# A change to a kernel

A Trainium2 kernel in raw Bass. Each change is traced through the code before it is run; then its result is given, and at the end why.

## The inputs

From the reference program:

~~~python
D_MODEL = 1024
BATCH = 1
SEQ = 512
DEPTH = 2
HEAD_DIM = 64
N_HEADS = D_MODEL // HEAD_DIM
N_MIXERS = 4
GROUP_HEADS = N_HEADS // N_MIXERS
GROUP_WIDTH = GROUP_HEADS * HEAD_DIM
D_FF = 4 * D_MODEL
NORM_EPS = 1e-6
Q_BLOCK = 128
NEG_INF = -1e30
FORCE = 1e30
TINY = 1e-30
N_BUCKETS = 32
MAX_DISTANCE = 128
N_BIAS_HEADS = 3 * GROUP_HEADS
MOBA_BLOCK = 256
MOBA_TOPK = 3
MOBA_Q_CHUNK = 64
NSA_KV_DIM = HEAD_DIM
CMP_LEN = 32
CMP_STRIDE = 16
CMP_HIDDEN = 256
SLC_LEN = 64
SLC_TOPN = 4
WINDOW = 512
DIFF_HALF = HEAD_DIM // 2
SPLIT_SIZES = ((GROUP_WIDTH,) * 3
               + (GROUP_WIDTH,) * 3
               + (GROUP_WIDTH,)
               + (NSA_KV_DIM,) * 6
               + (3 * GROUP_HEADS,)
               + (GROUP_WIDTH,) * 3)
D_IN = sum(SPLIT_SIZES)
D_FF_2 = 2816
D_POOL = 256
POOL_WINDOWS = (2, 4, 8, 16)
POOL_GROUP = D_POOL // len(POOL_WINDOWS)
D_CONV = 256
CONV_WIDTH = 3
NA_HEADS = 8
NA_HEAD_DIM = 64
D_NA = NA_HEADS * NA_HEAD_DIM
def setup_inputs(seed=0):
    out = dict(first_inputs(seed))
    for name, value in second_inputs(seed + 1).items():
        if name != "x":
            out[name + "_2"] = value
    return out
def setup_inputs(seed=0):
    import zlib
    import numpy as np
    out = dict(_drawn_inputs(seed))
    spreads = {}
    factors = {'cmp_pos_k': 23.094,
     'cmp_pos_v': 3.044,
     'diff_lambda': 15.2,
     'pool_scale_2': 3.249,
     'rpb_2': 64.0}
    for name, (base, spread) in spreads.items():
        noise = np.random.default_rng([zlib.crc32(name.encode()), seed]).standard_normal(out[name].shape)
        drawn = base * np.exp(spread * noise) if base else spread * noise
        out[name] = jnp.asarray(drawn.astype(out[name].dtype))
    for name, factor in factors.items():
        out[name] = (out[name] * factor).astype(out[name].dtype)
    return out
~~~

## The kernel

This version passes the check below. Parts that the changes do not touch are left out, as marked.

~~~python
import math
from collections import namedtuple
from contextlib import ExitStack
import numpy as np
import concourse.bass as bass
from concourse import mybir
ALU = mybir.AluOpType
ACT = mybir.ActivationFunctionType
AX = mybir.AxisListType
F32 = mybir.dt.float32
F32R = mybir.dt.float32r
P = 128
DEPTH = 2
SEQ = 512
D_MODEL = 1024
NT = SEQ // P
NC = D_MODEL // P
# ... lines 18 to 33 left out
DIFF_HALF = HEAD // 2
ALPHA = (2.0 * DEPTH) ** 0.25
POOL_WINDOWS = (2, 4, 8, 16)
GRID_W = 64
GRID_H = SEQ // GRID_W
NA_HEADS, NA_PAIRS = 8, 4
# ... lines 40 to 50 left out
PART = 8
PARTS1 = D_FF // P // PART
PARTS2 = (8, 8, 6)
assert sum(PARTS2) * P == D_FF2
SLOTS = 4
BLOCKS_AT = 12 * SEQ
PIECE = NC * P
R_ATT, R_OUT = 8, NC // SLOTS
R_UP, R_DOWN = PART // SLOTS, NC // SLOTS
ROUND_OUT = R_ATT
ROUND_MLP = ROUND_OUT + R_OUT
R_PART1 = R_UP + R_DOWN
ROUNDS1 = ROUND_MLP + PARTS1 * R_PART1
R_GU = [2 * n // SLOTS for n in PARTS2]
ROUNDS_FFN = sum(R_GU) + len(PARTS2) * R_DOWN
ROUND_NA = ROUNDS_FFN
NA_PIECES = 3 * NA_PAIRS + 8
ROUND_OUT2 = ROUND_NA + NA_PIECES // SLOTS
ROUND_FFN2 = ROUND_OUT2 + R_OUT
ROUNDS2 = ROUND_FFN2 + ROUNDS_FFN
ROUND_B2 = DEPTH * ROUNDS1
GP_SETUP = NC // 2
GP_MLP = 12 + NC
GP_PART1 = (PART + NC) // 2
GPS1 = GP_MLP + PARTS1 * GP_PART1
GP_FFN = sum(PARTS2) + len(PARTS2) * NC // 2
GP_NA = GP_FFN
GP_OUT2 = GP_NA + NA_PIECES // 2
GP_FFN2 = GP_OUT2 + NC // 2
GPS2 = GP_FFN2 + GP_FFN
GP_B2 = GP_SETUP + DEPTH * GPS1
SPLITS1, SPLITS2 = 1, 4
SPLIT_B2 = DEPTH * SPLITS1 + 1
ST_ATT, ST_MLP = range(2)
# ... lines 85 to 92 stand in the diff
NA_ORDER = ["v0", "q0", "k0"]
# ... lines 94 to 98 left out
STATS = 8
A_ORDER = ("c s w g p0 p1 C0 C1 v0 C2 C3 q0 C4 C5 k0 C6 C7 v1 "
           "q1 k1 v2 q2 k2 v3 q3 k3 v4 q4 k4 v5 q5 k5").split()
A_AT = {name: n for n, name in enumerate(A_ORDER)}
# ... lines 103 to 127 left out
    at, out = 0, {}
# ... lines 129 to 132 left out
CONST, CONST_W = columns(ident=P, ones=P, neg_rows=12, head_ones=P, strict=SEQ, cover=N_SLC, past=NT * N_SLC,
# ... lines 134 to 137 left out
def emit(nc, x_in, weights, const_in, bucket_in, par1_in, par2_in, table_in, rpb_in, out):
    with ExitStack() as ctx:
        def sb(name, shape, dtype=F32):
            return ctx.enter_context(nc.sbuf_tensor(name, shape, dtype))
        def sem(name):
            return ctx.enter_context(nc.semaphore(name))
        bias_rows = nc.dram_tensor("bias_rows", (12, SEQ + P), F32, kind="Internal").ap()
        bias_scratch = nc.dram_tensor("bias_scratch", (12, P, SEQ + P), F32, kind="Internal").ap()
        xT = sb("xT", [P, NC, SEQ])
        with ExitStack() as mixed_ctx:
            scaledH = mixed_ctx.enter_context(nc.sbuf_tensor("scaledH", [P, NC, SEQ], F32R))
        mixT = sb("mixT", [P, NC, SEQ])
        opH = sb("opH", [P, NC, SEQ], F32R)
        opL = sb("opL", [P, NC, SEQ], F32R)
        wraw = sb("wraw", [P, SLOTS, PIECE])
        wH = sb("wH", [P, SLOTS, PIECE], F32R)
        wL = sb("wL", [P, SLOTS, PIECE], F32R)
# ... lines 155 to 158 left out
            hidH = hidden_ctx.enter_context(nc.sbuf_tensor("hidH", [P, PART, SEQ], F32R))
            hidL = hidden_ctx.enter_context(nc.sbuf_tensor("hidL", [P, PART, SEQ], F32R))
# ... lines 161 to 164 left out
        with ExitStack() as scaled_ctx:
            scaled_ctx.enter_context(nc.sbuf_tensor("below_scaled", [P, 16 * SEQ], F32))
            scaledL = scaled_ctx.enter_context(nc.sbuf_tensor("scaledL", [P, NC, SEQ], F32R))
        big = sb("big", [P, 32 * SEQ])
        rows = sb("rows", [P, 2, SEQ])
# ... lines 170 to 174 left out
        def p2(name):
            return par2[:, PAR2[name][0]:PAR2[name][1]]
        ident, ones = c("ident"), c("ones")
        space = big[:, :].rearrange("p (f s) -> p f s", s=SEQ)
# ... lines 179 to 228 left out
        squares = space[:, 16:16 + NC, :]
        evac = space[:, 24:26, :]
# ... lines 231 to 236 stand in the diff
            assert place2[0] <= 1024
# ... lines 238 to 247 left out
        eps_norm, eps_ln, one_col = bit(1), bit(1), bit(1)
# ... lines 249 to 253 left out
        cmp_bias = sb("cmp_bias", [P, NT, HEADS, CMP_PAD])
        cmp_mask = sb("cmp_mask", [P, NT, HEADS, CMP_PAD])
# ... lines 256 to 261 stand in the diff
        acc = [bank("acc0"), bank("acc1")]
        scp = [bank("score0"), bank("score1")]
# ... lines 264 to 266 left out
        pieces_done = sem("pieces_done")
        evacuated = [sem("evacuated0"), sem("evacuated1")]
        const_rest = sem("const_rest")
# ... lines 270 to 276 stand in the diff
        pe_end, act_end, dve_end, pool_end = sem("pe_end"), sem("act_end"), sem("dve_end"), sem("pool_end")
        x_turned, vec_ready, vec_copied, tab_set, zeroed = (sem("x_turned"), sem("vec_ready"), sem("vec_copied"),
                                                            sem("tab_set"), sem("zeroed"))
        scaled_hi, scaled_lo, out_done = sem("scaled_hi"), sem("scaled_lo"), sem("out_done")
# ... lines 281 to 288 stand in the diff
        bias_loaded = [None if a is None else sem(f"bias_loaded{n}") for n, a in enumerate(stage_bias)]
# ... lines 290 to 311 left out
        def settle(eng, *waits):
            waits = [(s, eng.compute_val(value)) for s, value in waits]
            eng.wait_ge(const_loaded, 16)
            for s, value in waits:
                eng.wait_ge(s, value)
        def begin(eng, stage):
            settle(eng, *[(end, stage) for end in (pe_end, act_end, dve_end, pool_end)])
        def finish(eng, end):
            eng.drain().then_inc(end, 1)
# ... lines 321 to 356 left out
        def _(pe):
# ... lines 358 to 367 left out
            def group(j, rnd, gp, n=NC, hi=opH, lo=opL, ready=None):
                pe.wait_ge(evacuated[j % 2], gp + j // 2)
                product(j, rnd, acc[j % 2], n, hi, lo, ready)
            def four(rnd, gp, n=NC, hi=opH, lo=opL, ready=None):
                for j in range(SLOTS):
                    group(j, rnd, gp, n, hi, lo, ready if j == 0 else None)
            def down(rounds, gps, hids, n):
# ... lines 375 to 393 stand in the diff
                    pass
# ... lines 395 to 400 left out
            def three(accum, slot, w, k, first, last, hi=opH, lo=opL):
                pe.matmul(accum, wH[:, slot, w], hi[:, k, :], start=first, stop=False)
                pe.matmul(accum, wH[:, slot, w], lo[:, k, :], start=False, stop=False)
                return pe.matmul(accum, wL[:, slot, w], hi[:, k, :], start=False, stop=last)
            def attention(layer):
                at = layer * MAPS1
                done, gp = layer * (ROUNDS1 * SLOTS), layer * GPS1 + GP_SETUP
                def open_piece(name):
                    m = A_BANK[name]
# ... lines 410 to 426 stand in the diff
                        mm = three(to, slot, slice(k * P, (k + 1) * P), k, k == 0, k == NC - 1)
                        if k == NC - 1:
                            mm.then_inc(pieces_done, 1)
# ... lines 430 to 446 left out
                def compress(n):
                    slot = A_AT[f"C{n}"] % SLOTS
                    pe.wait_ge(split_done, done + (A_AT[f"C{n}"] + 1))
                    for k in range(per):
# ... lines 451 to 453 left out
                        to = scp[0][:, 0:CMP_HIDDEN]
                        pe.matmul(to, flatH[:, b], wH[:, slot, w], start=l == 0, stop=False)
# ... lines 456 to 462 stand in the diff
                    for t in range(NT):
# ... lines 464 to 620 left out
                rest_of(fill)
                rest_of(outs)
# ... lines 623 to 635 stand in the diff
                    mm = pe.matmul(accum, wL[:, slot, w], opH[:, k, :], start=False, stop=k == NC - 1)
                    if k == NC - 1:
                        mm.then_inc(pieces_done, 1)
                    if k in (2, 5, NC - 1):
                        yield
            def na_turn_values(layer, pair):
                pe.wait_ge(v_ready, layer * NA_PAIRS + (DEPTH * 6 + pair + 1))
# ... lines 643 to 649 stand in the diff
                gp = layer * GPS2 + (GP_B2 + GP_NA)
# ... lines 651 to 687 left out
# ... lines 688 to 695 stand in the diff
# ... lines 696 to 706 left out
                for i in range(2):
                    settle(pe, (pooled, layer * 2 + i + 1))
                    for g in range(2):
                        mm = pe.matmul(half_of(scp[i], g)[:, :], half_of(p2("pool_w"), g)[:, i * HEAD:(i + 1) * HEAD],
# ... lines 711 to 723 stand in the diff
                if k >= 2:
                    pe.wait_ge(evacuated[k % 2], k // 2)
# ... lines 726 to 740 left out
            with pe.Fori(0, DEPTH) as layer:
# ... lines 742 to 752 left out
                with pe.Fori(1, PARTS1) as part:
                    rounds = layer * ROUNDS1 + part * R_PART1 + ROUND_MLP
                    gps = layer * GPS1 + part * GP_PART1 + (GP_SETUP + GP_MLP)
# ... lines 756 to 776 stand in the diff
# ... lines 777 to 784 left out
        def _(act):
            def copy(to, src, scale=1.0):
                return act.activation(to, src, ACT.Copy, scale=scale)
            def power(rs, src, scale, eps, n_ready):
                act.activation(rs, src, ACT.Ln, scale=scale, bias=eps)
                act.drain()
                act.activation(rs, rs, ACT.Exp, scale=-0.5).then_inc(n_ready, 1)
            def op_high(src, k, n=None):
                if n is not None:
                    act.wait_ge(op_raw, n * NC + k + 1)
                copy(opH[:, k, :], src[:, k, :]).then_inc(op_hi, 1)
            def norm(n):
                act.wait_ge(summed, n + 1)
                power(rows[:, 0, :], scp[0][:, :], 1.0 / D_MODEL, eps_norm, rstd_ready)
# ... lines 799 to 816 stand in the diff
# ... lines 817 to 1003 left out
            def neighbourhood(layer):
# ... lines 1005 to 1055 left out
                for i in range(2):
# ... lines 1057 to 1063 stand in the diff
                    with act.Fori(0, r_gu) as r:
                        for j in range(2):
                            settle(act, (pieces_done, r * SLOTS + rounds * SLOTS + 2 * j + 1),
                                   *[(evacuated[1], r * 2 + count)][j:])
                            act.activation(evac[:, j, :], acc[0][:, :], ACT.Silu).then_inc(evacuated[0], 1)
# ... lines 1069 to 1075 stand in the diff
            act.preload_act_table_set("natural_log_exp_and_others")
            act.dma_start(bucket, bucket_in).then_inc(table_loaded, 16)
# ... lines 1078 to 1083 stand in the diff
                act.wait_ge(x_turned, k + 1)
                copy(xT[:, k, :], acc[0][:, :]).then_inc(evacuated[0], 1)
# ... lines 1086 to 1101 left out
            with act.Fori(0, DEPTH) as layer:
# ... lines 1103 to 1110 left out
                with act.Fori(0, PARTS1) as part:
                    gps = layer * GPS1 + part * GP_PART1 + (GP_SETUP + GP_MLP)
# ... lines 1113 to 1118 stand in the diff
            norm_high(DEPTH, xT)
            finish(act, act_end)
            with act.Fori(0, DEPTH) as layer:
                stage = layer * STAGES2 + ST_B2
# ... lines 1123 to 1132 stand in the diff
                              ).then_inc(rpb_loaded, 16)
                neighbourhood(layer)
# ... lines 1135 to 1148 stand in the diff
                copy(big[:, n * SEQ:(n + 1) * SEQ], acc[n % 2][:, :]).then_inc(out_copied, 1)
# ... lines 1150 to 1156 left out
        def _(dve):
            def split(rnd, slot):
                dve.wait_ge(w_loaded[slot], rnd * 16 + 32)
                dve.wait_ge(pieces_done, rnd * SLOTS + slot + 1)
                split_piece(slot)
            def split_piece(slot):
                dve.tensor_copy(wH[:, slot, :], wraw[:, slot, :])
# ... lines 1164 to 1199 stand in the diff
                g = gates[:, :, branch * HEADS:(branch + 1) * HEADS]
                return g.unsqueeze(3).to_broadcast([P, NT, HEADS, N_CMP])
            def attention(layer):
                at = layer * MAPS1
                gp = layer * GPS1 + GP_SETUP
# ... lines 1205 to 1551 left out
            def add_tile(rounds, r, j, scale):
                dve.wait_ge(pieces_done, r * SLOTS + rounds * SLOTS + j + 1)
                tile = r * SLOTS + j
                x = xT[:, tile, :] if isinstance(tile, int) else xT[:, bass.ds(tile, 1), :].rearrange("p a s -> p (a s)")
                if scale is None:
                    ins = dve.tensor_tensor(x, acc[j % 2][:, :], x, ALU.add)
                else:
                    ins = dve.scalar_tensor_tensor(x, x, scale, acc[j % 2][:, :], ALU.mult, ALU.add)
                ins.then_inc(evacuated[j % 2], 1)
            def add_out(rounds, scale=None):
                with dve.Fori(0, R_OUT) as r:
                    for j in range(SLOTS):
                        add_tile(rounds, r, j, scale)
                        split(r + rounds, j)
            def hidden_tile(a, tile):
                return a[:, bass.ds(tile, 1), :].rearrange("p a s -> p (a s)")
# ... lines 1568 to 1574 stand in the diff
                        for j in range(2):
                            split(r + rounds, 2 * j)
                            dve.wait_ge(silu_ready, silu + r * 2 + j + 1)
                            dve.wait_ge(pieces_done, r * SLOTS + rounds * SLOTS + 2 * j + 2)
                            dve.scalar_tensor_tensor(raw[:, j, :], acc[1][:, :], 0.5, evac[:, j, :], ALU.mult,
                                                     ALU.mult).then_inc(evacuated[1], 1)
                            dve.drain()
                            tile = r * 2 + j
                            dve.tensor_copy(hidden_tile(hidH, tile), raw[:, j, :])
# ... lines 1584 to 1590 stand in the diff
            dve.memset(eps_ln, LN_EPS)
# ... lines 1592 to 1606 left out
            with dve.Fori(0, DEPTH) as layer:
# ... lines 1608 to 1613 left out
                with dve.Fori(0, PARTS1) as part:
                    rounds = layer * ROUNDS1 + part * R_PART1 + ROUND_MLP
                    tiles = layer * (PARTS1 * PART) + part * PART
                    for j in range(PART):
# ... lines 1618 to 1621 left out
                        dve.scalar_tensor_tensor(evac[:, j % 2, :], acc[j % 2][:, :], 0.0, rows[:, 0, :],
                                                 ALU.max, ALU.mult).then_inc(evacuated[j % 2], 1)
                        dve.drain()
                        dve.tensor_tensor(raw[:, j % 2, :], evac[:, j % 2, :], evac[:, j % 2, :], ALU.mult)
                        split(rounds + j // SLOTS, j % SLOTS)
# ... lines 1627 to 1632 stand in the diff
            norm(2 * DEPTH, p1("final_norm"), xT, DEPTH * SPLITS1)
# ... lines 1634 to 1687 stand in the diff
# ... lines 1688 to 1712 left out
            finish(pool, pool_end)
# ... lines 1714 to 1720 stand in the diff
# ... lines 1721 to 1736 left out
                gps = layer * GPS1 + GP_SETUP
                for k in range(1, NC):
                    settle(pool, (chunk_squared, layer * NC + (k + 1)))
                    pool.tensor_tensor(stat, stat, chunk_squares[:, k % 2, :], ALU.add).then_inc(square_added, 1)
# ... lines 1741 to 1753 stand in the diff
                gp = layer * GPS2 + (GP_B2 + GP_NA)
                for pair in range(NA_PAIRS):
# ... lines 1756 to 1765 left out
                    if pair >= 2:
                        n = NA_AT[f"s{pair - 2}"]
# ... lines 1768 to 1777 stand in the diff
# ... lines 1778 to 1783 left out
        lo, hi = CONST[name]
# ... lines 1785 to 1822 left out
    at = np.concatenate([[0], np.cumsum(sizes)]).tolist()
# ... lines 1824 to 1850 left out
        for part in range(PARTS1):
# ... lines 1852 to 1856 left out
        def ffn(name):
            f0 = 0
            for n in PARTS2:
                for f in range(f0, f0 + n):
                    for part in ("gate", "up"):
                        put(g[f"{name}_w_{part}_2"][l][:, f * P:(f + 1) * P])
                for d in range(NC):
                    put(g[f"{name}_w_down_2"][l][f0 * P:(f0 + n) * P, d * P:(d + 1) * P])
                f0 += n
# ... lines 1866 to 1881 left out
        lo, hi = cols[name]
# ... lines 1883 to 1902 left out
        at = (RPB_PAD - 1 + (np.arange(NA_HEADS) * RPB_H * RPB_W)[None, :, None, None]
              + ((GRID_H - 1 - row)[:, None, None, None] + np.arange(GRID_H)[None, None, :, None]) * RPB_W
              - col[:, None, None, None] + np.arange(NA_REACH)[None, None, None, :])
# ... lines 1906 to 1934 left out
~~~

## The check

Each version is built for the chip and then run in the instruction-level simulator with its race detector on. The run must end, and the outputs must be finite and agree with the reference within bounds. A version can fail by a data race, a semaphore race, a deadlock, NaN or inf, wrong values, a read of memory that it has not written, or a refusal by the build. The simulator fills memory that was never written with NaN and refuses most reads of bytes that still belong to an earlier tile.

## Change 1, to the kernel above

~~~diff
--- before.py
+++ after.py
@@ -85,8 +85,8 @@
 STAGES1 = 2
 ST_FINAL = 1 + DEPTH * STAGES1
 ST_B2 = ST_FINAL + 1
-ST_FFN1, ST_LN0, ST_NA, ST_OUT2, ST_LN1, ST_FFN2, ST_LN2 = range(7)
-STAGES2 = 7
+ST_FFN1, ST_NA, ST_OUT2, ST_FFN2 = range(4)
+STAGES2 = 4
 ST_END = ST_B2 + DEPTH * STAGES2
 NA_UNITS = NA_PAIRS * NT
 NA_STEPS = NA_UNITS + 2
@@ -231,6 +231,8 @@
         raw = space[:, 26:28, :]
         chunk_squares = space[:, 28:30, :]
         stat = rows[:, 1, :]
+        square_sum, variance = space[:, 30, :], space[:, 31, :]
+        last_square = space[:, 30, :]
         place2 = [0]
         def bit(n):
             place2[0] += n
@@ -256,6 +258,8 @@
         pc = sb("pc", [P, NT, HEADS, CMP_PAD])
         pcg = sb("pcg", [P, NT, HEADS, CMP_PAD])
         beats = score[:, 0, :].rearrange("p (b n) -> p b n", b=2)
+        centre_row = sb("centre_row", [1, SEQ], F32R)
+        ones_row = sb("ones_row", [1, P], F32R)
         tab33 = sb("tab33", [N_BUCKETS + 1, 12])
         def bank(name):
             return ctx.enter_context(nc.psum_tensor(name, [P, SEQ], F32))
@@ -270,7 +274,12 @@
         const_loaded, x_loaded, table_loaded = sem("const_loaded"), sem("x_loaded"), sem("table_loaded")
         par_loaded, rpb_loaded = sem("par_loaded"), sem("rpb_loaded")
         split_done, high_done = sem("split_done"), sem("high_done")
-        op_raw, op_hi, op_lo, op_lo_pool = sem("op_raw"), sem("op_hi"), sem("op_lo"), sem("op_lo_pool")
+        op_raw, op_hi, op_lo = sem("op_raw"), sem("op_hi"), sem("op_lo")
+        last_squared, stat_full = sem("last_squared"), sem("stat_full")
+        centre_summed, centre_ready, centre_out, first_centred = (
+            sem("centre_summed"), sem("centre_ready"), sem("centre_out"), sem("first_centred"))
+        squares_added, ln_total, mean_squared, var_ready = (
+            sem("squares_added"), sem("ln_total"), sem("mean_squared"), sem("var_ready"))
         hid_ready, relu_ready = sem("hid_ready"), sem("relu_ready")
         bias_stored = sem("bias_stored")
         rows_stored, t5_loaded, stored = sem("rows_stored"), sem("t5_loaded"), sem("stored")
@@ -281,8 +290,8 @@
         squared, summed, rstd_ready = sem("squared"), sem("summed"), sem("rstd_ready")
         chunk_squared, square_added = sem("chunk_squared"), sem("square_added")
         stat_ready, ln_stat_ready = sem("stat_ready"), sem("ln_stat_ready")
-        ln_summed, centred, ln_squared, ln_var, ln_rstd, ln_scaled = (
-            sem("ln_summed"), sem("centred"), sem("ln_squared"), sem("ln_var"), sem("ln_rstd"), sem("ln_scaled"))
+        ln_summed, ln_squared, ln_var, ln_rstd, ln_scaled = (
+            sem("ln_summed"), sem("ln_squared"), sem("ln_var"), sem("ln_rstd"), sem("ln_scaled"))
         lam_dots, lam_exps = sem("lam_dots"), sem("lam_exps")
         v_ready = sem("v_ready")
         v_turned, v_copied = sem("v_turned"), sem("v_copied")
@@ -375,19 +384,48 @@
                 for r in range(R_DOWN):
                     four(r + rounds, r * 2 + gps, n, hidH, hidL,
                          (lambda k: (hid_ready, hids + k + 1)) if r == 0 else None)
-            def op_ready(n):
-                return lambda k: ((op_lo, op_lo_pool)[k % 2], n * (NC // 2) + (k // 2 + 1))
+            def first_pair(n, rnd, gp):
+                for j in range(2):
+                    pe.wait_ge(evacuated[j], gp)
+                    pe.wait_ge(split_done, rnd * SLOTS + (j + 1))
+                for k in range(NC):
+                    pe.wait_ge(op_hi, n * NC + (k + 1))
+                    w = slice(k * P, (k + 1) * P)
+                    for j in range(2):
+                        pe.matmul(acc[j][:, :], wH[:, j, w], opH[:, k, :], start=k == 0, stop=False)
+                        pe.matmul(acc[j][:, :], wL[:, j, w], opH[:, k, :], start=False, stop=False)
+                for j in range(2):
+                    for k in range(NC):
+                        pe.wait_ge(op_lo, n * NC + (k + 1))
+                        mm = pe.matmul(acc[j][:, :], wH[:, j, k * P:(k + 1) * P], opL[:, k, :],
+                                       start=False, stop=k == NC - 1)
+                    mm.then_inc(pieces_done, 1)
+            def centred_group(d, rounds, gp, n, hi, lo, m):
+                rnd, slot, accum = rounds + d // SLOTS, d % SLOTS, acc[d % 2][:, :]
+                pe.wait_ge(evacuated[d % 2], gp + d // 2)
+                pe.wait_ge(split_done, rnd * SLOTS + (slot + 1))
+                for k in range(n):
+                    w = slice(k * P, (k + 1) * P)
+                    pe.matmul(accum, wH[:, slot, w], hi[:, k, :], start=k == 0, stop=False)
+                    pe.matmul(accum, wH[:, slot, w], lo[:, k, :], start=False, stop=False)
+                    pe.matmul(accum, wL[:, slot, w], hi[:, k, :], start=False, stop=False)
+                    if d == 2 and k == n - 4:
+                        pe.wait_ge(evacuated[0], gp + 1)
+                        pe.matmul(scp[0][:, :], ones, xT[:, 0, :], start=True, stop=True).then_inc(centre_summed, 1)
+                if d == 2:
+                    pe.wait_ge(centre_ready, m + 1)
+                    pe.matmul(scp[1][:, :], ones_row[:, :], centre_row[:, :], start=True, stop=True
+                              ).then_inc(centre_out, 1)
+                pe.matmul(accum, ones_row[:, :], centre_row[:, :], start=False, stop=True).then_inc(pieces_done, 1)
             def norm(n):
-                settle(pe, (stat_ready, n))
+                settle(pe, (stat_full, n))
                 pe.matmul(scp[0][:, :], ones, stat, start=True, stop=True).then_inc(summed, 1)
                 finish(pe, pe_end)
-            def layer_norm(n):
-                settle(pe, (ln_stat_ready, n + 1))
+            def layer_norm(m):
+                settle(pe, (ln_total, m * 2 + 1))
                 pe.matmul(scp[0][:, :], ones, stat, start=True, stop=True).then_inc(ln_summed, 1)
-                for k in range(NC):
-                    pe.wait_ge(ln_squared, n * NC + k + 1)
-                    mm = pe.matmul(scp[1][:, :], ones, squares[:, k, :], start=k == 0, stop=k == NC - 1)
-                mm.then_inc(ln_var, 1)
+                settle(pe, (ln_total, m * 2 + 2))
+                pe.matmul(scp[1][:, :], ones, square_sum, start=True, stop=True).then_inc(ln_var, 1)
                 finish(pe, pe_end)
             def rest_of(fill):
                 for _ in fill:
@@ -410,17 +448,6 @@
                     pe.wait_ge(evacuated[m % 2], gp + m // 2)
                     pe.wait_ge(split_done, done + (A_AT[name] + 1))
                     return A_AT[name] % SLOTS, acc[m % 2][:, :]
-                def first_two(ready):
-                    c_slot, c_to = open_piece("c")
-                    s_slot, s_to = open_piece("s")
-                    for k in range(NC):
-                        pe.wait_ge(*ready(k))
-                        w = slice(k * P, (k + 1) * P)
-                        c_last = three(c_to, c_slot, w, k, k == 0, k == NC - 1)
-                        s_last = three(s_to, s_slot, w, k, k == 0, k == NC - 1)
-                        if k == NC - 1:
-                            c_last.then_inc(pieces_done, 1)
-                            s_last.then_inc(pieces_done, 1)
                 def piece(name):
                     slot, to = open_piece(name)
                     for k in range(NC):
@@ -456,7 +483,7 @@
                         pe.matmul(to, flatH[:, b], wL[:, slot, w], start=False, stop=False)
                         mm = pe.matmul(to, flatL[:, b], wH[:, slot, w], start=False, stop=l == CMP_LEN - 1)
                     mm.then_inc(pieces_done, 1)
-                first_two(op_ready(layer * SPLITS1))
+                first_pair(layer * SPLITS1, layer * ROUNDS1, gp)
                 rest_of(pieces(("w", "g", "p0", "p1")))
                 for i, name, to in ((1, "s", trp[0]), (2, "w", trp[1]), (3, "g", outp)):
                     landed(name)
@@ -623,13 +650,11 @@
                 for d in range(NC):
                     rest_of(out_group(d, MIX_ORDER[OUT_A:], d * OUT_B, OUT_A, 24 + NC + d))
                 finish(pe, pe_end)
-            def na_piece(layer, n, ready=None):
+            def na_piece(layer, n):
                 pe.wait_ge(evacuated[n % 2], layer * GPS2 + (GP_B2 + GP_NA + n // 2))
                 pe.wait_ge(split_done, layer * (ROUNDS2 * SLOTS) + ((ROUND_B2 + ROUND_NA) * SLOTS + n + 1))
                 slot, accum = n % SLOTS, acc[n % 2][:, :]
                 for k in range(NC):
-                    if ready is not None:
-                        pe.wait_ge(*ready(k))
                     w = slice(k * P, (k + 1) * P)
                     pe.matmul(accum, wH[:, slot, w], opH[:, k, :], start=k == 0, stop=False)
                     pe.matmul(accum, wH[:, slot, w], opL[:, k, :], start=False, stop=False)
@@ -643,7 +668,7 @@
                 for t in range(NT):
                     mm = pe.transpose(spare[:, t * P:(t + 1) * P], vT[:, t * P:(t + 1) * P], ident)
                 mm.then_inc(v_turned, 1)
-            def neighbourhood(layer, ready):
+            def neighbourhood(layer):
                 mb = layer * (2 * NA_UNITS) + DEPTH * MAPS1
                 nb = layer * (2 * NA_UNITS) + DEPTH * NORMS1
                 tb = layer * (2 * NA_UNITS) + DEPTH * TRS1
@@ -688,8 +713,8 @@
                 def fills():
                     for n in range(3, NA_PIECES):
                         yield from na_piece(layer, n)
-                for n in range(3):
-                    rest_of(na_piece(layer, n, ready if n == 0 else None))
+                first_pair(layer * SPLITS2 + SPLIT_B2, layer * ROUNDS2 + (ROUND_B2 + ROUND_NA), gp)
+                rest_of(na_piece(layer, 2))
                 na_turn_values(layer, 0)
                 fill = fills()
                 for i in range(NA_STEPS):
@@ -711,13 +736,24 @@
                                        half_of(side[:, i, :], g), start=True, stop=True)
                     mm.then_inc(pool_mm, 1)
                 finish(pe, pe_end)
-            def ffn(split, rounds, gps, hids):
+            def ffn(split, rounds, gps, hids, m):
                 for part, (r_gu, n) in enumerate(zip(R_GU, PARTS2)):
-                    with pe.Fori(0, r_gu) as r:
-                        four(r + rounds, r * 2 + gps, ready=op_ready(split) if part == 0 else None)
-                    down(rounds + r_gu, gps + n, hids, n)
+                    if part == 0:
+                        first_pair(split, rounds, gps)
+                        for j in range(2, SLOTS):
+                            group(j, rounds, gps)
+                    with pe.Fori(1 if part == 0 else 0, r_gu) as r:
+                        four(r + rounds, r * 2 + gps)
+                    if part == len(PARTS2) - 1:
+                        for d in range(NC):
+                            if d < 2:
+                                group(d, rounds + r_gu, gps + n, n, hidH, hidL,
+                                      (lambda k: (hid_ready, hids + k + 1)) if d == 0 else None)
+                            else:
+                                centred_group(d, rounds + r_gu, gps + n, n, hidH, hidL, m)
+                    else:
+                        down(rounds + r_gu, gps + n, hids, n)
                     rounds, gps, hids = rounds + r_gu + R_DOWN, gps + n + NC // 2, hids + n
-                finish(pe, pe_end)
             pe.wait_ge(const_loaded, 16)
             pe.wait_ge(x_loaded, 16)
             for k in range(NC):
@@ -756,21 +792,20 @@
                     with pe.Fori(0, R_UP) as r:
                         four(r + rounds, r * 2 + gps, NC, scaledH, scaledL)
                     down(rounds + R_UP, gps + PART // 2, layer * (PARTS1 * PART) + part * PART, PART)
-                finish(pe, pe_end)
-                norm(layer * 2 + 2)
+                norm(layer + 1)
             with pe.Fori(0, DEPTH) as layer:
                 stage = layer * STAGES2 + ST_B2
                 rounds, gps = layer * ROUNDS2 + ROUND_B2, layer * GPS2 + GP_B2
                 hids = layer * (2 * sum(PARTS2)) + DEPTH * PARTS1 * PART
-                ffn(layer * SPLITS2 + (SPLIT_B2 - 1), rounds, gps, hids)
+                ffn(layer * SPLITS2 + (SPLIT_B2 - 1), rounds, gps, hids, layer * 3)
                 layer_norm(layer * 3)
-                neighbourhood(layer, op_ready(layer * SPLITS2 + SPLIT_B2))
-                with pe.Fori(0, R_OUT) as r:
-                    four(rounds + r + ROUND_OUT2, gps + r * 2 + GP_OUT2,
-                         ready=op_ready(layer * SPLITS2 + (SPLIT_B2 + 1)))
-                finish(pe, pe_end)
+                neighbourhood(layer)
+                first_pair(layer * SPLITS2 + (SPLIT_B2 + 1), rounds + ROUND_OUT2, gps + GP_OUT2)
+                for d in range(2, NC):
+                    centred_group(d, rounds + ROUND_OUT2, gps + GP_OUT2, NC, opH, opL, layer * 3 + 1)
                 layer_norm(layer * 3 + 1)
-                ffn(layer * SPLITS2 + (SPLIT_B2 + 2), rounds + ROUND_FFN2, gps + GP_FFN2, hids + sum(PARTS2))
+                ffn(layer * SPLITS2 + (SPLIT_B2 + 2), rounds + ROUND_FFN2, gps + GP_FFN2, hids + sum(PARTS2),
+                    layer * 3 + 2)
                 layer_norm(layer * 3 + 2)
             begin(pe, ST_END)
             for n in range(2 * NT):
@@ -799,18 +834,27 @@
             def norm_high(at, to):
                 for k in range(NC):
                     op_high(to, k, at)
-            def layer_norm(n):
+            def centred_squares(m, gp):
+                act.wait_ge(centre_summed, m + 1)
+                copy(centre_row[:, :], scp[0][0:1, :], -1.0 / P).then_inc(centre_ready, 1)
                 for k in range(NC):
-                    act.wait_ge(centred, n * NC + k + 1)
-                    act.activation(squares[:, k, :], xT[:, k, :], ACT.Square).then_inc(ln_squared, 1)
-                act.wait_ge(ln_var, n + 1)
-                power(rows[:, 0, :], scp[1][:, :], 1.0 / D_MODEL, eps_ln, ln_rstd)
-            def shift(n, which):
+                    if k < 2:
+                        act.wait_ge(first_centred, m + 1)
+                    else:
+                        settle(act, (evacuated[k % 2], gp + (k // 2 + 1)), (squares_added, m * NC + (k - 1)))
+                    act.activation(chunk_squares[:, k % 2, :], xT[:, k, :], ACT.Square).then_inc(ln_squared, 1)
+            def layer_norm(m, at, which):
+                act.wait_ge(ln_summed, m + 1)
+                act.activation(variance, scp[0][:, :], ACT.Square, scale=1.0 / D_MODEL).then_inc(mean_squared, 1)
+                act.wait_ge(var_ready, m + 1)
+                power(rows[:, 0, :], variance, 1.0, eps_ln, ln_rstd)
+                biases = [p2("ln_b")[:, which * NC + k:which * NC + k + 1] for k in range(NC)]
                 for k in range(NC):
-                    act.wait_ge(ln_scaled, n * NC + k + 1)
-                    bias = p2("ln_b")[:, which * NC + k:which * NC + k + 1]
-                    act.activation(opH[:, k, :], xT[:, k, :], ACT.Identity, bias=bias)
-                    act.activation(xT[:, k, :], xT[:, k, :], ACT.Identity, bias=bias).then_inc(op_hi, 1)
+                    act.wait_ge(ln_scaled, m * NC + k + 1)
+                    act.activation(opH[:, k, :], xT[:, k, :], ACT.Identity, bias=biases[k]).then_inc(op_hi, 1)
+                for k in range(NC):
+                    act.wait_ge(op_lo, at * NC + k + 1)
+                    act.activation(xT[:, k, :], xT[:, k, :], ACT.Identity, bias=biases[k])
                 finish(act, act_end)
             def load_t5(to, head, heads, loaded):
                 act.dma_start(to, bass.AP(bias_scratch.tensor, head * (P * (SEQ + P)) + (P - 1),
@@ -1057,7 +1101,7 @@
                     act.wait_ge(pool_mm, layer * 2 + i + 1)
                     act.activation(mixT[:, i, :], scp[i][:, :], ACT.Copy, scale=p2("pool_scale")[:, i:i + 1])
                 finish(act, act_end)
-            def ffn(stage, rounds, count):
+            def ffn(stage, rounds, count, m, at, which):
                 begin(act, stage)
                 act.preload_act_table(ACT.Silu)
                 for r_gu, n in zip(R_GU, PARTS2):
@@ -1069,7 +1113,8 @@
                             act.drain().then_inc(silu_ready, 1)
                     rounds, count = rounds + r_gu + R_DOWN, count + n + NC // 2
                 act.preload_act_table_set("natural_log_exp_and_others")
-                finish(act, act_end)
+                centred_squares(m, count - NC // 2)
+                layer_norm(m, at, which)
             def load_par1(layer):
                 act.dma_start(par1[:, :], par1_in[bass.ds(layer, 1)].rearrange("o p n -> p (o n)")
                               ).then_inc(par_loaded, 16)
@@ -1078,6 +1123,7 @@
             act.dma_start(tab33[0:N_BUCKETS, :], table_in).then_inc(table_loaded, 16)
             load_par1(0)
             act.wait_ge(const_loaded, 16)
+            copy(ones_row[:, :], ones[0:1, :])
             act.wait_ge(zeroed, 1)
             copy(tab33[N_BUCKETS:N_BUCKETS + 1, :], c("neg_rows")[N_BUCKETS:N_BUCKETS + 1, :]).then_inc(tab_set, 1)
             for k in range(0, NC, 2):
@@ -1113,6 +1159,8 @@
                     for j in range(PART):
                         settle(act, (evacuated[j % 2], gps + (j // 2 + 1)))
                         act.activation(hidH[:, j, :], evac[:, j % 2, :], ACT.Square).then_inc(relu_ready, 1)
+                settle(act, (evacuated[1], layer * GPS1 + (GPS1 + GP_SETUP)))
+                act.activation(last_square, xT[:, NC - 1, :], ACT.Square).then_inc(last_squared, 1)
                 finish(act, act_end)
             begin(act, ST_FINAL)
             norm(2 * DEPTH)
@@ -1123,10 +1171,8 @@
                 begin(act, stage + ST_FFN1)
                 act.dma_start(par2[:, :], par2_in[bass.ds(layer, 1), :, 0:PAR2_W].rearrange("o p n -> p (o n)")
                               ).then_inc(par_loaded, 16)
-                ffn(stage + ST_FFN1, layer * ROUNDS2 + ROUND_B2, layer * GPS2 + GP_B2)
-                begin(act, stage + ST_LN0)
-                layer_norm(layer * 3)
-                shift(layer * 3, 0)
+                ffn(stage + ST_FFN1, layer * ROUNDS2 + ROUND_B2, layer * GPS2 + GP_B2,
+                    layer * 3, layer * SPLITS2 + SPLIT_B2, 0)
                 begin(act, stage + ST_NA)
                 act.dma_start(rpb_raw.rearrange("p h r k -> p (h r k)"),
                               par2_in[bass.ds(layer, 1), :, PAR2_W:PAR2_W + raw_size].rearrange("o p n -> p (o n)")
@@ -1135,14 +1181,10 @@
                 begin(act, stage + ST_OUT2)
                 for k in range(NC):
                     op_high(mixT, k)
-                finish(act, act_end)
-                begin(act, stage + ST_LN1)
-                layer_norm(layer * 3 + 1)
-                shift(layer * 3 + 1, 1)
-                ffn(stage + ST_FFN2, layer * ROUNDS2 + (ROUND_B2 + ROUND_FFN2), layer * GPS2 + (GP_B2 + GP_FFN2))
-                begin(act, stage + ST_LN2)
-                layer_norm(layer * 3 + 2)
-                shift(layer * 3 + 2, 2)
+                centred_squares(layer * 3 + 1, layer * GPS2 + (GP_B2 + GP_OUT2))
+                layer_norm(layer * 3 + 1, layer * SPLITS2 + (SPLIT_B2 + 2), 1)
+                ffn(stage + ST_FFN2, layer * ROUNDS2 + (ROUND_B2 + ROUND_FFN2), layer * GPS2 + (GP_B2 + GP_FFN2),
+                    layer * 3 + 2, layer * SPLITS2 + (SPLIT_B2 + 3), 2)
             begin(act, ST_END)
             for n in range(2 * NT):
                 act.wait_ge(out_turned, n + 1)
@@ -1164,36 +1206,71 @@
                 dve.drain()
                 dve.tensor_tensor(wL[:, slot, :], wraw[:, slot, :], wH[:, slot, :].bitcast(F32), ALU.subtract
                                   ).then_inc(split_done, 1)
-            def chunk_low(src, n, k):
-                settle(dve, (op_hi, n * NC + k + 1))
-                dve.tensor_tensor(opL[:, k, :], src[:, k, :], opH[:, k, :].bitcast(F32), ALU.subtract
-                                  ).then_inc(op_lo, 1)
-            def op_low(src, n):
-                for k in range(0, NC, 2):
-                    chunk_low(src, n, k)
+            def low_parts(src, n):
+                for k in range(NC):
+                    settle(dve, (op_hi, n * NC + k + 1))
+                    dve.tensor_tensor(opL[:, k, :], src[:, k, :], opH[:, k, :].bitcast(F32), ALU.subtract
+                                      ).then_inc(op_lo, 1)
             def norm(n, gain, to, at):
                 dve.wait_ge(rstd_ready, n + 1)
                 for k in range(NC):
                     dve.scalar_tensor_tensor(to[:, k, :], xT[:, k, :], gain[:, k:k + 1], rows[:, 0, :],
                                              ALU.mult, ALU.mult).then_inc(op_raw, 1)
-                    if k % 2 == 0 and k > 0:
-                        chunk_low(to, at, k - 2)
-                chunk_low(to, at, NC - 2)
-            def layer_norm(n, which, at):
-                dve.wait_ge(ln_summed, n + 1)
+                low_parts(to, at)
+            def add_centred(rounds, m, scale):
+                for d in range(NC):
+                    add_tile(rounds, d // SLOTS, d % SLOTS, scale)
+                    if d == 2:
+                        dve.drain()
+                        dve.wait_ge(centre_out, m + 1)
+                        for k in range(2):
+                            ins = dve.tensor_tensor(xT[:, k, :], scp[1][:, :], xT[:, k, :], ALU.add)
+                        ins.then_inc(first_centred, 1)
+                    if d == 3:
+                        add_square(m, 2)
+                    if d < NC - 1:
+                        split(rounds + d // SLOTS, d % SLOTS)
+                    if d == 2:
+                        dve.wait_ge(ln_squared, m * NC + 2)
+                        dve.tensor_tensor(square_sum, chunk_squares[:, 0, :], chunk_squares[:, 1, :], ALU.add
+                                          ).then_inc(squares_added, 2)
+                    if 3 <= d < NC - 1:
+                        add_square(m, d)
+                dve.drain()
+                dve.wait_ge(ln_stat_ready, m + 1)
+                dve.tensor_tensor(stat, stat, xT[:, NC - 1, :], ALU.add).then_inc(ln_total, 1)
+                add_square(m, NC - 1, ln_total)
+            def add_square(m, k, done=None):
+                dve.drain()
+                dve.wait_ge(ln_squared, m * NC + (k + 1))
+                dve.tensor_tensor(square_sum, square_sum, chunk_squares[:, k % 2, :], ALU.add
+                                  ).then_inc(done or squares_added, 1)
+            def layer_norm(m, which, at):
+                gains = [p2("ln_g")[:, which * NC + k:which * NC + k + 1] for k in range(NC)]
+                biases = [p2("ln_b")[:, which * NC + k:which * NC + k + 1] for k in range(NC)]
+                def centre(k):
+                    dve.scalar_tensor_tensor(xT[:, k, :], scp[0][:, :], -1.0 / D_MODEL, xT[:, k, :], ALU.mult, ALU.add)
+                def scale(k):
+                    dve.scalar_tensor_tensor(xT[:, k, :], xT[:, k, :], gains[k], rows[:, 0, :], ALU.mult, ALU.mult
+                                             ).then_inc(ln_scaled, 1)
+                dve.wait_ge(mean_squared, m + 1)
+                centre(0)
+                dve.wait_ge(ln_var, m + 1)
+                dve.scalar_tensor_tensor(variance, scp[1][:, :], 1.0 / D_MODEL, variance, ALU.mult, ALU.subtract
+                                         ).then_inc(var_ready, 1)
+                for k in (1, 2):
+                    centre(k)
+                dve.drain()
+                dve.wait_ge(ln_rstd, m + 1)
                 for k in range(NC):
-                    dve.scalar_tensor_tensor(xT[:, k, :], scp[0][:, :], -1.0 / D_MODEL, xT[:, k, :],
-                                             ALU.mult, ALU.add).then_inc(centred, 1)
-                dve.drain()
-                dve.wait_ge(ln_rstd, n + 1)
+                    scale(k)
+                    if k + 3 < NC:
+                        centre(k + 3)
+                        dve.drain()
                 for k in range(NC):
-                    dve.scalar_tensor_tensor(xT[:, k, :], xT[:, k, :],
-                                             p2("ln_g")[:, which * NC + k:which * NC + k + 1], rows[:, 0, :],
-                                             ALU.mult, ALU.mult).then_inc(ln_scaled, 1)
-                    if k % 2 and k > 1:
-                        chunk_low(xT, at, k - 3)
-                chunk_low(xT, at, NC - 2)
-                finish(dve, dve_end)
+                    settle(dve, (op_hi, at * NC + k + 1))
+                    dve.scalar_tensor_tensor(opL[:, k, :], xT[:, k, :], biases[k], opH[:, k, :].bitcast(F32),
+                                             ALU.add, ALU.subtract).then_inc(op_lo, 1)
             def t5_cols(a, hh, t):
                 return a[:, hh, SEQ - (t + 1) * P:SEQ]
             def gates_of(branch):
@@ -1568,7 +1645,7 @@
             def hidden_low(tile, value):
                 dve.tensor_tensor(hidden_tile(hidL, tile), value, hidden_tile(hidH, tile).bitcast(F32), ALU.subtract
                                   ).then_inc(hid_ready, 1)
-            def ffn(stage, rounds, silu):
+            def ffn(stage, rounds, silu, m, which, at, par_at=None):
                 begin(dve, stage)
                 for part, (r_gu, n) in enumerate(zip(R_GU, PARTS2)):
                     with dve.Fori(0, r_gu) as r:
@@ -1584,7 +1661,14 @@
                             dve.drain()
                             hidden_low(tile, raw[:, j, :])
                             split(r + rounds, 2 * j + 1)
-                    add_out(rounds + r_gu, ALPHA if part == 0 else None)
+                    if part < len(PARTS2) - 1:
+                        add_out(rounds + r_gu, ALPHA if part == 0 else None)
+                    else:
+                        add_centred(rounds + r_gu, m, None)
+                        if par_at is not None:
+                            dve.wait_ge(par_loaded, par_at)
+                        layer_norm(m, which, at)
+                        split(rounds + r_gu + 1, SLOTS - 1)
                     rounds, silu = rounds + r_gu + R_DOWN, silu + n
                 finish(dve, dve_end)
             dve.memset(eps_norm, NORM_EPS)
@@ -1627,6 +1711,9 @@
                         dve.wait_ge(relu_ready, tiles + j + 1)
                         hidden_low(j, raw[:, j % 2, :])
                     add_out(rounds + R_UP)
+                dve.wait_ge(stat_ready, layer * 2 + 2)
+                dve.wait_ge(last_squared, layer + 1)
+                dve.tensor_tensor(stat, stat, last_square, ALU.add).then_inc(stat_full, 1)
                 finish(dve, dve_end)
             begin(dve, ST_FINAL)
             dve.wait_ge(par_loaded, 16 * (DEPTH + 1))
@@ -1634,54 +1721,40 @@
             finish(dve, dve_end)
             with dve.Fori(0, DEPTH) as layer:
                 stage = layer * STAGES2 + ST_B2
-                ffn(stage + ST_FFN1, layer * ROUNDS2 + ROUND_B2, layer * (2 * sum(PARTS2)))
-                begin(dve, stage + ST_LN0)
-                dve.wait_ge(par_loaded, layer * 16 + 16 * (DEPTH + 2))
-                layer_norm(layer * 3, 0, layer * SPLITS2 + SPLIT_B2)
+                ffn(stage + ST_FFN1, layer * ROUNDS2 + ROUND_B2, layer * (2 * sum(PARTS2)),
+                    layer * 3, 0, layer * SPLITS2 + SPLIT_B2, layer * 16 + 16 * (DEPTH + 2))
                 begin(dve, stage + ST_NA)
                 neighbourhood(layer)
                 begin(dve, stage + ST_OUT2)
-                op_low(mixT, layer * SPLITS2 + (SPLIT_B2 + 1))
-                add_out(layer * ROUNDS2 + (ROUND_B2 + ROUND_OUT2), ALPHA)
+                low_parts(mixT, layer * SPLITS2 + (SPLIT_B2 + 1))
+                out_rounds = layer * ROUNDS2 + (ROUND_B2 + ROUND_OUT2)
+                add_centred(out_rounds, layer * 3 + 1, ALPHA)
+                layer_norm(layer * 3 + 1, 1, layer * SPLITS2 + (SPLIT_B2 + 2))
+                split(out_rounds + 1, SLOTS - 1)
                 finish(dve, dve_end)
-                begin(dve, stage + ST_LN1)
-                layer_norm(layer * 3 + 1, 1, layer * SPLITS2 + (SPLIT_B2 + 2))
                 ffn(stage + ST_FFN2, layer * ROUNDS2 + (ROUND_B2 + ROUND_FFN2),
-                    layer * (2 * sum(PARTS2)) + sum(PARTS2))
-                begin(dve, stage + ST_LN2)
-                layer_norm(layer * 3 + 2, 2, layer * SPLITS2 + (SPLIT_B2 + 3))
+                    layer * (2 * sum(PARTS2)) + sum(PARTS2), layer * 3 + 2, 2, layer * SPLITS2 + (SPLIT_B2 + 3))
         @block.gpsimd
         def _(pool):
-            def add_chunks(gp, ready, squared):
-                for k in range(NC):
+            def add_squares(gp):
+                for k in range(NC - 1):
                     settle(pool, (evacuated[k % 2], gp + (k // 2 + 1)))
                     pool.drain()
-                    if squared:
-                        to = stat if k == 0 else chunk_squares[:, k % 2, :]
-                        pool.tensor_tensor(to, xT[:, k, :], xT[:, k, :], ALU.mult)
-                        pool.drain()
-                        if k > 0:
-                            pool.tensor_tensor(stat, stat, to, ALU.add)
-                    elif k > 0:
-                        pool.tensor_tensor(stat, xT[:, 0, :] if k == 1 else stat, xT[:, k, :], ALU.add)
-                pool.drain().then_inc(ready, 1)
-            def stat_stage(stage, gp, ready, squared):
+                    to = stat if k == 0 else chunk_squares[:, k % 2, :]
+                    pool.tensor_tensor(to, xT[:, k, :], xT[:, k, :], ALU.mult)
+                    pool.drain()
+                    if k > 0:
+                        pool.tensor_tensor(stat, stat, to, ALU.add)
+                pool.drain().then_inc(stat_ready, 1)
+            def add_centred(stage, m, gp):
                 begin(pool, stage)
-                add_chunks(gp, ready, squared)
-                finish(pool, pool_end)
-            def out_stage(stage, n, gp, ready, squared):
-                begin(pool, stage)
-                op_low(mixT, n)
-                add_chunks(gp, ready, squared)
-                finish(pool, pool_end)
-            def op_low(src, n):
-                for k in range(1, NC, 2):
-                    settle(pool, (op_hi, n * NC + k + 1))
-                    pool.tensor_tensor(opL[:, k, :], src[:, k, :], opH[:, k, :].bitcast(F32), ALU.subtract
-                                       ).then_inc(op_lo_pool, 1)
-            def low_stage(stage, src, n):
-                begin(pool, stage)
-                op_low(src, n)
+                settle(pool, (first_centred, m + 1))
+                pool.tensor_tensor(stat, xT[:, 0, :], xT[:, 1, :], ALU.add)
+                for k in range(2, NC - 1):
+                    settle(pool, (evacuated[k % 2], gp + (k // 2 + 1)))
+                    pool.drain()
+                    pool.tensor_tensor(stat, stat, xT[:, k, :], ALU.add)
+                pool.drain().then_inc(ln_stat_ready, 1)
                 finish(pool, pool_end)
             def window_means(i):
                 border = max(POOL_WINDOWS)
@@ -1714,7 +1787,7 @@
             with pool.Fori(0, DEPTH) as layer:
                 stage = layer * STAGES1 + 1
                 begin(pool, stage + ST_ATT)
-                op_low(mixT, layer * SPLITS1)
+                settle(pool, (rstd_ready, layer * 2 + 1))
                 pool.memset(blkL[:, :, :].bitcast(F32), 0.0).then_inc(low_cleared, 1)
                 at = layer * MAPS1
                 settle(pool, (sel_done, layer + 1))
@@ -1741,13 +1814,14 @@
                     pool.drain()
                 pool.drain().then_inc(stat_ready, 1)
                 finish(pool, pool_end)
-                stat_stage(stage + ST_MLP, gps + (GPS1 - NC // 2), stat_ready, True)
-            low_stage(ST_FINAL, xT, DEPTH * SPLITS1)
+                begin(pool, stage + ST_MLP)
+                add_squares(gps + (GPS1 - NC // 2))
+                finish(pool, pool_end)
+            finish(pool, pool_end)
             with pool.Fori(0, DEPTH) as layer:
                 stage = layer * STAGES2 + ST_B2
                 gps = layer * GPS2 + GP_B2
-                stat_stage(stage + ST_FFN1, gps + (GP_FFN - NC // 2), ln_stat_ready, False)
-                low_stage(stage + ST_LN0, xT, layer * SPLITS2 + SPLIT_B2)
+                add_centred(stage + ST_FFN1, layer * 3, gps + (GP_FFN - NC // 2))
                 begin(pool, stage + ST_NA)
                 settle(pool, (rpb_loaded, layer * 16 + 16))
                 mb = layer * (2 * NA_UNITS) + DEPTH * MAPS1
@@ -1768,10 +1842,8 @@
                         settle(pool, (evacuated[n % 2], gp + (n // 2 + 1)))
                         window_means(pair - 2)
                 finish(pool, pool_end)
-                out_stage(stage + ST_OUT2, layer * SPLITS2 + (SPLIT_B2 + 1), gps + GP_OUT2, ln_stat_ready, False)
-                low_stage(stage + ST_LN1, xT, layer * SPLITS2 + (SPLIT_B2 + 2))
-                stat_stage(stage + ST_FFN2, gps + (GPS2 - NC // 2), ln_stat_ready, False)
-                low_stage(stage + ST_LN2, xT, layer * SPLITS2 + (SPLIT_B2 + 3))
+                add_centred(stage + ST_OUT2, layer * 3 + 1, gps + GP_OUT2)
+                add_centred(stage + ST_FFN2, layer * 3 + 2, gps + (GPS2 - NC // 2))
 def _bucket(n):
     exact = N_BUCKETS // 2
     nf = np.maximum(n, 1).astype(np.float32)
~~~

### Trace

1. The diff, hunk by hunk.
   - Stages: `STAGES2` 7 to 4; the LN stages go.
   - Buffers: `square_sum` = space 30, `variance` = space 31, `last_square` = space 30; new `centre_row`, `ones_row` ([1, ·], F32R). About 2.5 KiB per partition.
   - Semaphores: `op_lo_pool` and `centred` removed; nine added.
   - PE: `first_pair`, `centred_group`, new `layer_norm`; `first_two` removed; `norm` waits on `stat_full`; several `finish(pe, pe_end)` removed.
   - ACT: `centred_squares`, `layer_norm`, `last_square`, `ones_row` copy.
   - DVE: `low_parts`, `add_centred`, `add_square`, `layer_norm`, split of the last slot moved.
   - Pool: `add_squares` to NC-2, `add_centred`, low parts removed, a `rstd_ready` settle.

2. Do the stage counts balance? `begin(eng, s)` needs all four ends at s. B1 has two stages per layer.
   - PE: printed code removed one `finish` after the MLP, and `norm` keeps its own. Its attention ends with `finish`, so two per layer remain if the removed one was extra. Previously PE had attention, MLP and norm finishes: three against `STAGES1 = 2`.
   - The old `norm` waited on `(stat_ready, n)` with argument layer*2+2, and its finish belonged to it. The old total needs a check: ACT has attention and MLP, and DVE the same.

3. Resolving the PE count. In the old B2 layer, PE finished in ffn, `layer_norm`, neighbourhood, out, `layer_norm`, ffn, `layer_norm`: seven, equal to `STAGES2 = 7`. In the old B1 layer an extra finish would put `pe_end` ahead of the others, so `begin` would be weaker on PE but would not hang. Lines 742 to 752 are left out, and they may hold a norm call inside the layer. PE's part of the norm between attention and MLP is also unprinted: attention itself ends with `finish(pe, pe_end)`. The semaphore is also incremented by `norm(n)`, where `layer + 1` now replaces `layer*2 + 2`. The mid-layer statistics (`stat_ready` layer*2+1) use a left-out wait.

4. Stage arithmetic for B1. Old: `ST_FINAL = 1 + DEPTH*STAGES1 = 5`, `ST_B2 = 6`. Begin of ST_FINAL requires five ends from each engine.
   - ACT: setup 1, then two per layer, gives 5; `finish` after `norm_high` gives 6.
   - DVE gives the same, and Pool the same with the retained bare `finish(pool, pool_end)`.
   - PE needs 6 at ST_B2. Setup contributes some f0 (left out, in lines 726 to 740). Old PE per layer was attention, MLP finish, norm finish. If the setup region finishes once before the first norm, the old total is 1+2*3 = 7.
   - With two per layer plus setup one, the new total is 5 at ST_FINAL. ST_B2 = 6 then needs one more PE finish, and the printed code between the two Fori loops has none.

5. Does that starve `begin(act, stage + ST_FFN1)` at 6? The `out` region's finish is in `attention`, but setup's finishes are unseen. An initial norm for layer 0 would follow setup, and such a norm would contribute a finish. The new condition `stat_full` is satisfied at n = 0 trivially, and `norm(layer + 1)` at the end of layer 0 waits for 1. So an initial call would be `norm(0)`, waiting for 0; the setup region would instead hold a separate finish. Setup finish 1 plus norm(0) finish 1 gives 2, then two per layer gives 6, which is what ST_B2 requires. The old code would give 8, above need. At layer 0 attention, `begin` at 1 needs only one. No printed line shows a deficit, so this closes as undecided by the printed lines.

6. Is `stat_full` enough for PE's norm? DVE waits for `stat_ready` 2l+2 and `last_squared` l+1, then adds. At layer 0, Pool increments `stat_ready` once mid-layer and once after, so 2 is reached. ACT's `last_square` reads chunk 7 after evacuated[1] reaches the layer's end, GP_SETUP+(l+1)*GPS1, which is the count after d=7. Space 30 is within big; in the MLP `hidH`, `hidL` and `scaledL` lie below 24, and evac, raw and `chunk_squares` are 24 to 29. The stage `begin` separates it from attention.

7. Counts in `first_pair`: `split_done` >= rnd*4+1 and +2. The deferred last split is slot 3 of round+1, issued after `layer_norm`, so slots 0 and 1 of the next round are not yet needed. Splits run in order: add round 0 slots 0 to 3, round 1 slots 0 to 2, then slot 3. These split the next contents of those slots: `split(rnd, slot)` waits `pieces_done` rnd*4+slot+1, meaning the piece was consumed. `first_pair` therefore needs slots 0 and 1 of the next round, split at d=4 and 5. It then needs `op_lo`, which precedes the deferred split on DVE; only slot 3 depends on that split. No cycle.

8. `op_lo` counts: 8 per split, in order on DVE. `op_hi` likewise, `n*NC+(k+1)`. The final split of B1 is n=DEPTH*1=2, so B2 starts at SPLIT_B2-1 = 2. Layer 0 LN0 uses 3, NA's `first_pair` 3, OUT2 4, LN1 5, ffn 5, LN2 6, next layer's ffn 4+2 = 6. Consistent.

9. `centred_group` d=2: PE waits evacuated[0] >= gp+1, DVE's add of d=0. The matmul `ones` by `xT[:, 0, :]` sums chunk 0 over 128 partitions in fp32 and gives scp[0]. ACT scales by -1/128, so `centre_row` holds minus chunk 0's mean in F32R. PE adds it to scp[1] and to acc for d = 2 to 7, DVE adds scp[1] to chunks 0 and 1. All chunks shift by one identical rounded row, so LayerNorm is invariant. For an ffn, n=6 in the last part gives k == 2: met. For OUT2, n=8 gives k == 4: met.
   The interleaved scp matmul uses another bank, so acc's written bits survive. The ones row has K=1, M=128, and both operands start at partition 0.

10. Is the shift applied before scaling? x = x*ALPHA + acc for OUT2, where acc includes the shift and chunk 0 is post-add. Consistent. DVE's d=2 add comes before the wait on `centre_out`; PE issues `centre_out` before d=2's `pieces_done`. Then split(d=2) waits only `pieces_done`, which is met. ACT squares 0 and 1 after `first_centred`. Chunks 0 and 1 on DVE: `add_tile` d=2 is drained before them, and DVE d=1 completed earlier.

11. Square ring: k=2 writes slot 0 and waits `squares_added` >= m*8+1; DVE adds 2 at the first sum. k=3 needs m*8+2, met by the same sum. k=4 needs 3, from `add_square(2)`. Increments per m: 2 for the first pair, then k=2, 3, 4, 5, 6 give 5, total 7. But `add_square(m, 7, ln_total)` increments `ln_total`, so `squares_added` gains 7 per m while the waits use m*NC = 8m.

12. Testing that: is anything else added? At d=3, `add_square(m, 2)` runs before the split, then `3 <= d < 7` adds d=3. At d=4, 5, 6 come 4, 5, 6. Total 2+5 = 7. For m=1, k=2 waits 8+1 = 9. `squares_added` starts m=1 at 7 and the pair sum brings 9: met. k=3 waits 10: `add_square(2)` brings 10, and it needs only `ln_squared` 8+3, which k=2 gives. k=4 waits 11: `add_square(3)` brings 11, after k=3. k=5 waits 12: from square 4.

13. For m=2 the start is 14. k=2 waits 17, but the pair sum brings 16. The next increment is `add_square(m, 2)`, which waits `ln_squared` >= 2*8+3 = 19. ACT has issued k=0 and k=1, so `ln_squared` is 18, and increment 19 comes from k=2 itself, which waits for 17. ACT waits for DVE and DVE waits for ACT. Other increments of `squares_added` are none in the printed code.
   - Could `.then_inc(squares_added, 2)` or `begin` reset it? No line does.
   - m = layer*3+2 is reached in layer 0 by the second ffn. Its parts 0 and 1 run first, and the last part stalls at d=3.

14. Other places. ACT's `copy(ones_row, ones[0:1, :])` follows `const_loaded` and comes before every `centre_ready` increment, for which PE waits, so it is written before use. `variance` is written by ACT, then by DVE after `ln_var`, and both are ordered. `ln_total` counts are 2m+1 and 2m+2, both from DVE in order. PE's K=128 sum reads `square_sum` after the second.

15. Forecast: the most certain fault is the `squares_added` count, 7 per normalisation against a stride of `NC` = 8. It survives m=0 and m=1 by slack and closes a circular wait at m=2 on every schedule. No race was found ahead of it on the printed lines. The expected first failure is a hang.

Verdict before the run: it deadlocks (chance of passing: 6 in 100).

### Result

The version deadlocked.

~~~text
DeadlockException: Deadlock detected!
simulate(): machine quiescent with 7 timeline(s) still parked — deadlock:
  Core 0: ACT waits for DVE, DVE waits for ACT.
  The program has branches, so an instruction said to be still to come may never run.
  Core 0: ACT is stuck at I-10371 (Activation, kernel.py:845): squares_added (Sem124) is 16 and must be >= 17. DVE I-12946 (TensorTensor, kernel.py:1235) adds 2 on each pass of its loop, and DVE is stuck in that loop at I-14515; 17 more instructions would add to it.
  Core 0: DVE is stuck at I-14515 (TensorTensor, kernel.py:1246): ln_squared (Sem154) is 18 and must be >= 19. ACT I-9620 (Activation, kernel.py:845) adds 1 on each pass of its loop, and ACT is stuck in that loop at I-10371; 23 more instructions would add to it.
  Core 0: PL is stuck at I-15129 (Drain, just before kernel.py:1756): evacuated0 (Sem105) is 188 and must be >= 189. ACT I-9526 (Activation, kernel.py:1112) adds 1 on each pass of its loop, and ACT is stuck in that loop at I-10371; 41 more instructions would add to it.
  Core 0: PE is stuck at I-8020 (RegisterAlu, just before kernel.py:409): evacuated0 (Sem105) is 188 and must be >= 189. ACT I-9526 (Activation, kernel.py:1112) adds 1 on each pass of its loop, and ACT is stuck in that loop at I-10371; 41 more instructions would add to it.
  Core 0: SP is stuck at I-15170 (FusedRegOps, just before kernel.py:339): split_done (Sem113) is 371 and must be >= 372. DVE I-12420 (TensorTensor, kernel.py:1207) adds 1 on each pass of its loop, and DVE is stuck in that loop at I-14515; 83 more instructions would
~~~

## Trying a fix

Step 13 found this: m=2 starts `squares_added` at 14. ACT at line 845 sees 16 and needs 17; DVE at line 1246 sees `ln_squared` 18 and needs 19. ACT's wait must step by the seven increments made, so its stride becomes `NC - 1`; `ln_squared` keeps `NC`.

~~~diff
--- before.py
+++ after.py
@@ -842,5 +842,5 @@
                         act.wait_ge(first_centred, m + 1)
                     else:
-                        settle(act, (evacuated[k % 2], gp + (k // 2 + 1)), (squares_added, m * NC + (k - 1)))
+                        settle(act, (evacuated[k % 2], gp + (k // 2 + 1)), (squares_added, m * (NC - 1) + (k - 1)))
                     act.activation(chunk_squares[:, k % 2, :], xT[:, k, :], ACT.Square).then_inc(ln_squared, 1)
             def layer_norm(m, at, which):
~~~

With base 7m, the pair sum brings 7m+2, which frees k=2 and k=3. Each later square needs only the sum of the square two before it, and k=7 needs 7m+6 from `add_square(m, 5)`. Each ring slot is still read before it is overwritten. The two normalisations already run used the same code, but the second layer and the values were never reached, so a second fault may have been hidden there. Chance of passing: 84 in 100.

The patched version passed the check.

The patched version passes, so the stride was the fault and no other showed behind it in the simulator; it was not run on a chip. The patch cures the fault. It gives up no part of the change and adds no order beyond the guard on the two slots of `chunk_squares`. No other printed wait needs mending: `ln_squared` does gain `NC` in each normalisation. The run does not test the guard alone.

## Why change 1 failed

A wait whose base grows with each pass must not grow by more than one pass adds, or, once the slack is used up, it cannot be met. `squares_added` gains 7, since chunk 7 goes through `add_square(m, NC - 1, ln_total)`. The rule comes from the code's semaphore arithmetic, by which a chip would hang too (not run); the Trainium skill's page on debugging hangs names unsatisfiable semaphore waits as a cause. Before the change `layer_norm` gave each square its own place in `squares`, so it needed no such wait.

The trace in hindsight. The forecast was right. Steps 11 to 13 decided it, and their count of 7 against a stride of 8 holds. Step 12's "k=4 waits 11: `add_square(3)` brings 11" is right for m = 1 and shows the slack used up; step 11's "k=4 needs 3, from `add_square(2)`" holds at m = 0. Step 11's "k=3 needs m*8+2, met by the same sum" is false beyond m = 0: at m = 1 the pair sum gives 9 and k=3 waits for 10, which comes from `add_square(m, 2)`, as step 12 says.

Step 1 miscounts the semaphores: the diff adds ten, not nine. Step 4 calls Pool's bare `finish(pool, pool_end)` retained, but the diff adds it, in place of `low_stage(ST_FINAL, ...)`. Step 10 says that the split at d=2 waits only for `pieces_done`, but `split` also waits for `w_loaded[slot]`. Step 7 first says that slots 0 and 1 of the next round are not yet needed; `first_pair` waits for both, as its later sentence says, and it is slot 3 that is not yet needed. None of these bears on the deadlock.

Steps 3 to 5 rested on left-out lines, with a guess at the setup finishes. The failing run settles that doubt as far as the stall: PE, ACT, DVE and Pool all ran into the B2 loop, so `ST_B2` was reached. The patched version passed, which settles the later stages in the simulator.

To carry over. When a wait uses a per-pass stride on a semaphore, count the increments of one whole pass, leaving out any that a parameter such as `done` sends elsewhere, and run enough passes to use up any slack that hides a shortfall; here it took the third.
